# A change to a kernel

A Trainium2 kernel in raw Bass. Each change is traced through the code before it is run; then its result is given, and at the end why.

## The inputs

From the reference program:

~~~python
D_MODEL = 1024
BATCH = 1
SEQ = 1024
DEPTH = 2
DEC_BATCH = 8
DEC_SEQ = 8
PAST_LEN = 1024
PAGE_SIZE = 128
N_MIXERS = 2
N_A_LAYERS = (DEPTH + 1) // 2
N_B_LAYERS = DEPTH // 2
P_DIM = 256
EPS = 1e-6
ROPE_THETA = 10000.0
CHUNK = 128
A_WIDTH = 2 * D_MODEL
A_GROUPS = 8
A_GROUP_DIM = A_WIDTH // A_GROUPS
N_HEADS = 8
HEAD_DIM = D_MODEL // N_HEADS
N_KV_HEADS = 2
B_WIDTH = N_HEADS * HEAD_DIM
KV_WIDTH = N_KV_HEADS * HEAD_DIM
IDX_HEADS = 8
IDX_DIM = 64
TOPK_MAX = 256
Q_BLOCK = 128
B_SPLITS = (B_WIDTH, KV_WIDTH, KV_WIDTH, IDX_HEADS * IDX_DIM, IDX_DIM, IDX_HEADS, B_WIDTH)
B_IN = sum(B_SPLITS)
kernel_name = 'hybrid_gmlp_dsa_decode_step'
_drawn_inputs = setup_inputs
def setup_inputs(seed: int = 0) -> dict:
    key = jax.random.key(seed)
    ks = jax.random.split(key, 24)
    n_pages = PAST_LEN // PAGE_SIZE
    n_pool = (DEC_BATCH * n_pages * 5) // 4
    nrm = lambda k, shape, scale=1.0: jax.random.normal(k, shape, jnp.float32) * scale
    page_table = jax.random.permutation(ks[5], n_pool)[:DEC_BATCH * n_pages].reshape(DEC_BATCH, n_pages).astype(jnp.int32)
    return {
        'x_prompt': nrm(ks[0], (BATCH, SEQ, D_MODEL)),
        'x_sample': nrm(ks[1], (DEC_BATCH, DEC_SEQ, D_MODEL)),
        'cache_k': nrm(ks[2], (n_pool, N_B_LAYERS, PAGE_SIZE, N_KV_HEADS, HEAD_DIM)),
        'cache_v': nrm(ks[3], (n_pool, N_B_LAYERS, PAGE_SIZE, N_KV_HEADS, HEAD_DIM)),
        'cache_ik': nrm(ks[4], (n_pool, N_B_LAYERS, PAGE_SIZE, IDX_DIM)),
        'page_table': page_table,
        'p_prompt': nrm(ks[6], (DEPTH, BATCH, SEQ, P_DIM)),
        'p_sample': nrm(ks[7], (DEPTH, DEC_BATCH, DEC_SEQ, P_DIM)),
        'g_norm': 1.0 + nrm(ks[8], (DEPTH, D_MODEL), 0.05),
        'w_in_a': nrm(ks[9], (N_A_LAYERS, D_MODEL, 3 * A_WIDTH), D_MODEL ** -0.5),
        'w_s_a': nrm(ks[10], (N_A_LAYERS, A_GROUPS, CHUNK, CHUNK), CHUNK ** -0.5),
        'b_s_a': 1.0 + nrm(ks[11], (N_A_LAYERS, A_GROUPS, CHUNK), 0.1),
        'g_v_a': 1.0 + nrm(ks[12], (N_A_LAYERS, A_WIDTH), 0.05),
        'w_out_a': nrm(ks[13], (N_A_LAYERS, A_WIDTH, D_MODEL), A_WIDTH ** -0.5),
        'w_in_b': nrm(ks[14], (N_B_LAYERS, D_MODEL, B_IN), D_MODEL ** -0.5),
        'g_q_b': 1.0 + nrm(ks[15], (N_B_LAYERS, HEAD_DIM), 0.05),
        'g_k_b': 1.0 + nrm(ks[16], (N_B_LAYERS, HEAD_DIM), 0.05),
        'g_ik_b': 1.0 + nrm(ks[17], (N_B_LAYERS, IDX_DIM), 0.05),
        'w_out_b': nrm(ks[18], (N_B_LAYERS, B_WIDTH, D_MODEL), B_WIDTH ** -0.5),
        'g_pe': 1.0 + nrm(ks[19], (DEPTH, D_MODEL), 0.05),
        'w_pe_gate': nrm(ks[20], (DEPTH, D_MODEL, D_MODEL), D_MODEL ** -0.5),
        'w_pe_proj': nrm(ks[21], (DEPTH, P_DIM, D_MODEL), P_DIM ** -0.5),
    }
def setup_inputs(seed=0):
    import zlib
    import numpy as np
    out = dict(_drawn_inputs(seed))
    spreads = {}
    factors = {'g_q_b': 8.0, 'g_pe': 5.063}
    for name, (base, spread) in spreads.items():
        noise = np.random.default_rng([zlib.crc32(name.encode()), seed]).standard_normal(out[name].shape)
        drawn = base * np.exp(spread * noise) if base else spread * noise
        out[name] = __import__('jax').numpy.asarray(drawn.astype(out[name].dtype))
    for name, factor in factors.items():
        out[name] = (out[name] * factor).astype(out[name].dtype)
    return out
~~~

## The kernel

This version passes the check below. Parts that the changes do not touch are left out, as marked.

~~~python
from contextlib import ExitStack
import numpy as np
import concourse.bass as bass
from concourse import mybir
F32 = mybir.dt.float32
F32R = mybir.dt.float32r
BF16 = mybir.dt.bfloat16
I32 = mybir.dt.int32
U32 = mybir.dt.uint32
ALU = mybir.AluOpType
ACT = mybir.ActivationFunctionType
AX = mybir.AxisListType
P = 128
D = 1024
KD = D // P
SEQ, DEC_B, DEC_T = 1024, 8, 8
NS = DEC_B * DEC_T
NT = NS + SEQ
TP = NT + 4
NC3 = TP // 3
# ... lines 21 to 29 left out
PAST = PAGE * NPAGE
NH, DH, NKV, REP = 8, 128, 2, 4
IH, ID = 8, 64
TOPK = 256
SLS = PAST + NS
# ... lines 35 to 37 left out
BANK = 512
# ... lines 39 to 41 left out
GROUPS = [(0, 576, 4, True, 2), (576, 512, 4, False, 1)]
# ... lines 43 to 47 left out
def tile_cols(j):
    return (0, NS) if j == 0 else (NS + CHUNK * (j - 1), CHUNK)
# ... lines 50 to 58 left out
class Turn:
    def __init__(self, sems, before):
        self.sems, self.before = sems, before
    def __getitem__(self, name):
        return self.sems[name]
    def at(self, name, value):
        return self.before[name] + value
# ... lines 66 to 68 left out
    def link(self, instruction):
        instruction.then_inc(self.sem, 1)
        self.n += 1
        self.eng.wait_ge(self.sem, self.i * self.per + self.n)
    def enter(self, i, per):
        self.i, self.per, self.at = i, per, self.n
# ... lines 75 to 78 left out
def hybrid_trunk(nc, x_prompt, x_sample, cache_k, cache_v, cache_ik, page_table, p_prompt, p_sample,
# ... lines 80 to 84 left out
    with ctx:
        def sem(name):
            return ctx.enter_context(nc.semaphore(name))
        at = [(nc.sbuf_base + 63) // 64 * 64]
# ... lines 89 to 102 left out
        ident = fixed("ident", [P, P])
        ones = fixed("ones", [P, P])
        gains = fixed("gains", [P, NGAIN])
        gn = gains[:, 0:2 * KD].rearrange("p (l f) -> p l f", l=2)
# ... lines 107 to 109 left out
        eps = fixed("eps", [P, 1])
        ss = fixed("ss", [P, 9])
        sv = fixed("sv", [P, 5])
        rv = fixed("rv", [P, 5])
        rx = fixed("rx", [P, 9])
# ... lines 115 to 119 left out
        rbc = fixed("rbc", [P, TP])
# ... lines 121 to 167 left out
        hhi = pl("hhi", [P, KD, TP], F32R)
        H1 = D0 + KD * TP * 4
        H2 = (END - KD * TP * 4) // 32 * 32
        hlo = nc.alloc_sbuf_tensor_at("hlo", [P, KD, TP], F32R, offset=H2)
# ... lines 172 to 181 left out
        hfb = pl("hfb", [P, 2, TP])
# ... lines 183 to 222 left out
        swp2, rbc2 = (nc.alloc_sbuf_tensor_at(n, [P, TP], F32, offset=H1 + q * ROW) for q, n in enumerate(("swp2", "rbc2")))
# ... lines 224 to 251 left out
        def old_probs(b):
            return Ps[:, b % 2 * BANK:(b % 2 + 1) * BANK]
        def new_probs(b):
            return rsb[0:NS, 2 + b % 2, 0:NS]
        pring = [swp, tq, sqt, rbc]
        NR = len(pring)
        hring = [sqt, rbc, swp, tq]
# ... lines 259 to 263 left out
        PS = ctx.enter_context(nc.psum_tensor("PS", [P, 8, BANK], F32))
        PSF = PS[:].rearrange("p b n -> p (b n)")
        def slot3(s):
            return PS[:, 3 * s:3 * s + 3, 0:NC3]
        GB, EB, SB = 4, 1, (0, 3, 7)
        gate_ps, embed_ps = PS[:, GB:GB + 3, 0:NC3], PS[:, EB:EB + 3, 0:NC3]
# ... lines 270 to 275 left out
        cst, cst_dma = sem("cst"), sem("cst_dma")
        dv, av, gv_ = sem("dv"), sem("av"), sem("gp_own")
        x_in = [sem(f"x_in{s}") for s in range(9)]
        x_tr, x_sq, x_ev, x_rt, x_dg = (sem(n) for n in ("x_tr", "x_sq", "x_ev", "x_rt", "x_dg"))
        x_g, x_hi, x_lo = sem("x_g"), sem("x_hi"), sem("x_lo")
        gn_in = sem("gn_in")
# ... lines 282 to 288 stand in the diff
                                           "yhi", "ylo", "xup")}
        sA = [Turn(gmlp, {n: g * {"vmm": 4 * NRND, "vlw": NRND, "vst": 5 * NRND, "vsq": 5 * NRND, "rv": 2,
                                  "xup": KD}.get(n, KA) for n in gmlp}) for g in range(2)]
        def v_tiles(g):
            return ([(4, NS)] if g == 0 else []) + [(c, P) for c in range(4)]
        def v_bank(g, r, t):
# ... lines 295 to 307 left out
        sG = [Turn(embed_sems, {n: l * {"pin": 32, "pein": 16, "ptr": 6, "phi": 6, "plo": 8}.get(n, KD)
                                for n in embed_sems}) for l in range(2)]
        stat, sq7 = sem("stat"), sem("sq7")
# ... lines 311 to 318 left out
        qq = {n: sem(f"qq_{n}") for n in ("swa", "t1d", "add", "st", "end", "rt")}
        kk_ = {n: sem(f"k_{n}") for n in ("swa", "t1d", "sum", "rt", "done", "vev", "st")}
# ... lines 321 to 324 left out
        ss_ = {n: sem(f"ss_{n}") for n in ("pre", "tr", "ev", "mm", "re", "sum", "wt", "cp", "ok")}
        cs_ok = sem("cs_ok")
        bit_thr, bit_cnt = sem("bit_thr"), sem("bit_cnt")
        def tried(kind, t):
            n = KV_TRIES.index((kind, t))
            return EARLY_BITS + n, 2 * EARLY_BITS + sum(2 if k == "pair" else 1 for k, _ in KV_TRIES[:n])
# ... lines 331 to 380 left out
        def gemm(pe, par, out, rhs_hi, rhs_lo, first=True, last=True, kwait=None, first_k=1, order=range(KD),
                 steps=range(KD)):
            for i in steps:
# ... lines 384 to 386 left out
                for n, (w, r) in enumerate(((whi, rhs_hi), (whi, rhs_lo), (wlo, rhs_hi))):
                    for o, (c0, cn) in out:
                        mm = nc.tensor.matmul(o, w[par][:, k, :], r(k, c0, cn),
                                              start=first and i == 0 and n == 0,
                                              stop=last and i == KD - 1 and n == 2)
            return mm
        def norm_pe(pe, s, cols):
            for c, (a, n) in enumerate(cols):
                if c >= 2:
                    pe.wait_ge(s["rt"], s.at("rt", c - 1))
                nc.tensor.matmul(PS[:, 6 + c % 2, 0:n], ones[:], acc[:, a:a + n],
                                 start=True, stop=True).then_inc(s["sum"], 1)
        def gate_sums(pe, s, layer):
            pe.wait_ge(stat, 2 if layer == 0 else 4)
            pe.wait_ge(sq7, (1, 3)[layer])
            for c, (a, n) in enumerate(ALL_COLS):
                nc.tensor.matmul(PS[:, SB[c], 0:n], ones[:], acc[:, a:a + n], start=True, stop=False)
                nc.tensor.matmul(PS[:, SB[c], 0:n], ones[:], sig[:, a:a + n],
                                 start=False, stop=True).then_inc(s["sum"], 1)
        def gate_roots(act, s):
            for c, (a, n) in enumerate(ALL_COLS):
                act.wait_ge(s["sum"], s.at("sum", c + 1))
                nc.scalar.activation(rbc[:, a:a + n], PS[:, SB[c], 0:n], ACT.Sqrt,
                                     bias=eps[:], scale=1.0 / D).then_inc(s["rt"], 1)
        def gate_hi(act, layer, k):
# ... lines 412 to 417 left out
            nc.scalar.activation(hhi[:, k, :], xT[:, k, :], ACT.Copy,
                                 scale=gp[:, layer, k:k + 1]).then_inc(nG[layer]["hi"], 1)
        def gate_lo(dve, layer, i):
# ... lines 421 to 426 left out
            nc.vector.scalar_tensor_tensor(hlo[:, k, :], xT[:, k, :], gp[:, layer, k:k + 1], hhi[:, k, :].bitcast(F32),
                                           ALU.mult, ALU.subtract).then_inc(nG[layer]["lo"], 1)
        def gate_square(act, layer):
            act.wait_ge(w_used, U_GATE[layer])
            if layer == 0:
                act.wait_ge(sA[1]["xup"], sA[1].at("xup", KD + 2))
            else:
                act.wait_ge(oy["xup"], KD + 2)
            nc.scalar.activation(sig[:], xT[:, KD - 1, :], ACT.Square).then_inc(sq7, 1)
# ... lines 436 to 462 stand in the diff
            nc.scalar.activation(hi(k), hf(k), ACT.Copy).then_inc(s["hi"], 1)
        def norm_inverse(dve, own, s, cols):
            for c, (a, n) in enumerate(cols):
                dve.wait_ge(s["rt"], s.at("rt", c + 1))
                own.link(nc.vector.reciprocal(rbc[:, a:a + n], rbc[:, a:a + n]))
        def norm_tile(dve, s, k, a, n, g, hf, hi, lo, r):
            if k < KD:
# ... lines 470 to 472 left out
                nc.vector.scalar_tensor_tensor(hf(k).rearrange("p (b n) -> p b n", n=w),
                                               xT[:, k, a:a + n].rearrange("p (b n) -> p b n", n=w), g(k), r,
                                               ALU.mult, ALU.mult).then_inc(s["hf"], 1)
            if k >= 1:
                dve.wait_ge(s["hi"], s.at("hi", k))
                dve.wait_ge(s["hf"], s.at("hf", k))
                nc.vector.tensor_tensor(lo(k - 1), hf(k - 1), hi(k - 1).bitcast(F32),
                                        ALU.subtract).then_inc(s["lo"], 1)
        def norm_dve(dve, own, s, cols, *tile):
            a, n = cols[0][0], sum(c[1] for c in cols)
# ... lines 483 to 497 stand in the diff
            for g in pages:
                page = eng.value_load(ptab[0:1, b * NPAGE + g:b * NPAGE + g + 1],
                                      min_val=0, max_val=cache_k.shape[0] - 1)
                eng.dma_start(dst(g), src[bass.ds(page, 1), 0].rearrange("a s g d -> s (a g d)")).then_inc(done, 16)
        def value_sem(b):
            if b < DEC_B - 2:
# ... lines 504 to 511 left out
        def _(sp):
# ... lines 513 to 516 left out
            def slab(w, row, col):
                return w[row:row + D, bass.ds(col, P)]
            def pair(w, col, i, ff):
                return w[:, bass.ds(col + 2 * P * i, 2 * P)][:, ff * P:(ff + 1) * P]
            def v_load(g, m):
# ... lines 522 to 524 left out
                src = w_in_a[0][2 * P * q:2 * P * (q + 1), AW + BANK * r:AW + BANK * (r + 1)]
                sp.dma_start(v_weight(wraw, m), src.rearrange("(k p) c -> p k c", p=P)).then_inc(w_raw[m % 2], 16)
            V_AFTER = {1: 0, 4: 1, 6: 2}
            for j in range(9):
                c0, n = tile_cols(j)
# ... lines 530 to 534 left out
            for g in range(2):
# ... lines 536 to 540 left out
                with sp.Fori(0, KD) as i:
                    for half in range(2):
                        unit(half, U_A[g] + 3 * KA + 2 * i + half, slab(w_out_a[0], half * D, i * P))
# ... lines 544 to 562 left out
            sp.wait_ge(nB["sum"], nB.at("sum", 2))
# ... lines 564 to 567 left out
            sp.wait_ge(nB["hf"], nB.at("hf", KD))
# ... lines 569 to 626 left out
        def _(pool):
            own = Tally(pool, gv_)
            nc.gpsimd.memset(ones[:], 1.0).then_inc(cst, 1)
            nc.gpsimd.memset(eps[:], EPS).then_inc(cst, 1)
            nc.gpsimd.memset(acc[:], 0.0).then_inc(cst, 1)
            nc.gpsimd.memset(xT[:, :, NT:TP], 0.0).then_inc(cst, 1)
            nc.gpsimd.memset(ss[:], 1.0).then_inc(cst, 1)
# ... lines 634 to 639 left out
            for row, src in ((0, g_pe.rearrange("l (f p) -> (l f) p", p=P)),
                             (2 * KD, g_v_a.rearrange("l (f p) -> (l f) p", p=P)),
                             (2 * KD + KA, g_q_b), (2 * KD + KA + 1, g_k_b)):
                pool.dma_start(more_rows[row:row + src.shape[0], :], src).then_inc(cst_dma, 16)
# ... lines 644 to 653 left out
            for g in range(2):
                c0, n, _, _, np_ = GROUPS[g]
# ... lines 656 to 668 left out
                pool.wait_ge(nA[g]["sum"], nA[g].at("sum", np_))
# ... lines 670 to 677 left out
            def gate_pool(layer, last):
                s, base = sG[layer], U_GATE[layer]
                pool.wait_ge(nG[layer]["sum"], nG[layer].at("sum", 3))
                own.link(nc.gpsimd.memset(acc[:], 0.0))
                nc.gpsimd.memset(pThi[:, :, NT:TP].bitcast(F32), 0.0).then_inc(s["plo"], 1)
                nc.gpsimd.memset(pTlo[:, :, NT:TP].bitcast(F32), 0.0).then_inc(s["plo"], 1)
# ... lines 684 to 745 left out
        def _(act):
# ... lines 747 to 755 left out
            def x_square(j):
# ... lines 757 to 760 left out
                nc.scalar.activation(sqdump[0:n, :], xtile(j)[0:n, :], ACT.Square,
                                     accum_out=ss[0:n, j:j + 1]).then_inc(x_sq, 1)
            def x_roots(j0, j1):
                act.wait_ge(x_sq, j1)
                nc.scalar.activation(rx[:, j0:j1], ss[:, j0:j1], ACT.Sqrt, bias=eps[:],
                                     scale=1.0 / D).then_inc(x_rt, 1)
            def early_copy(j):
                c0, n = tile_cols(j)
# ... lines 769 to 781 left out
            for g in range(2):
                c0, n, nch, has_s, np_ = GROUPS[g]
# ... lines 784 to 814 left out
                def r_copy(c):
                    a, m = group_cols(0)[c]
                    act.wait_ge(nA[0]["sum"], c + 1)
                    nc.scalar.activation(rbc[:, a:a + m], PS[:, 7, 0:m], ACT.Copy).then_inc(x_ev, 1)
                def v_square(r, t):
                    c, rows = tiles[t]
# ... lines 821 to 824 left out
                    nc.scalar.activation(vdump[0:rows].rearrange("p (f d) -> p f d", d=P),
                                         v_raw[0:rows, 4 * r:4 * r + 4, c * P:(c + 1) * P], ACT.Square,
                                         accum_out=vsum[0:rows, c, r:r + 1]).then_inc(s["vsq"], 1)
                for r in range(NRND):
                    if has_s:
                        v_done(act, g, r, 0)
                        if r == 0:
                            act.wait_ge(x_dg, 2)
                        else:
                            act.wait_ge(s["vst"], s.at("vst", nt * (r - 1) + 1))
                        nc.scalar.activation(vlow[:], PS[NS:P, v_bank(g, r, 0), :], ACT.Copy,
                                             scale=rxs[NS:P, 0:1]).then_inc(s["vlw"], 1)
# ... lines 837 to 840 left out
                    for m in range(6, 9) if r < NRND - 1 else ():
# ... lines 842 to 844 left out
                        if g == 0 and r == 2:
                            for k in range(3 * (m - 6), min(3 * (m - 5), KD)):
                                norm_hi(act, nA[0], k, *group_hi(0))
                act.wait_ge(s["rv"], s.at("rv", 1))
                nc.scalar.activation(rv[:], sv[:], ACT.Sqrt, bias=eps[:], scale=1.0 / AW).then_inc(s["rv"], 1)
# ... lines 850 to 863 left out
                for f in range(KD):
# ... lines 865 to 867 left out
                    if g == 0:
                        norm_hi(act, nA[1], f, *group_hi(1))
# ... lines 870 to 901 left out
                        for ff in range(2):
                            tile(i, ff)
            def store_tile(f):
                act.wait_ge(y_ev, 3 * f + 4)
                act.dma_start(y_sample.rearrange("b t d -> (b t) d")[:, f * P:(f + 1) * P],
                              ystage[0:NS, f % 2, 0, :]).then_inc(y_st[f % 2], 16)
# ... lines 908 to 918 stand in the diff
                        last = nc.scalar.activation(as3(dst[a:a + size, :]), slot3(slot)[b:b + size], ACT.Copy,
                                                    scale=1.0 if scale is None else scale[b:b + size])
                return last
            split_unit(U_IQ + 1)
            act.wait_ge(w_used, U_IK + 1)
            nc.scalar.activation(as3(sqt[0:ID, :]), slot3(0)[0:ID], ACT.Square).then_inc(kk_["swa"], 1)
            for q in range(2):
                nc.scalar.activation(as3(ikT[ID * q:ID * q + ID, :]), slot3(0)[0:ID], ACT.Copy, scale=gqk[0:ID, 2:3])
                for a, b in ((0, ID // 2), (ID // 2, 0)):
                    nc.scalar.activation(as3(swp[ID * q + a:ID * q + a + ID // 2, :]), slot3(0)[b:b + ID // 2],
                                         ACT.Copy, scale=gqk[b:b + ID // 2, 2:3])
            nc.scalar.activation(as3(iwT[:]), slot3(0)[ID:ID + IH], ACT.Copy).then_inc(kk_["swa"], 1)
            def roots(n, dim, root=rbc):
                for c, (a, m) in enumerate(ALL_COLS):
                    act.wait_ge(kk_["sum"], 3 * n + c + 1)
                    nc.scalar.activation(root[:, a:a + m], PS[:, 6 + c % 2, 0:m], ACT.Sqrt, bias=eps[:],
                                         scale=1.0 / dim).then_inc(kk_["rt"], 1)
# ... lines 936 to 945 left out
            def score_relu(m):
                b, c, h = SCORES[m]
                n = min(BANK, (b + 1) * P - c * BANK)
# ... lines 949 to 954 left out
            def pair_counts(thr_n, cnt_n):
                act.wait_ge(bit_thr, thr_n + 1)
                for j, b in enumerate(ABLK):
                    act.wait_ge(bit_cnt, cnt_n + j)
                    nc.scalar.activation(admp[:, 0:(b + 1) * P], area(b), ACT.Sign, bias=thr[:, b - 2:b - 1],
                                         scale=-1.0, accum_out=cnt[:, b - 2:b - 1]).then_inc(bit_cnt, 1)
            def sample_count():
                nc.scalar.activation(admp[0:NS, 0:SLS], scs[:], ACT.Sign, bias=thr[0:NS, 6:7], scale=-1.0,
# ... lines 963 to 977 left out
            def ikT_evac(b):
                act.wait_ge(ss_["tr"], b + 1)
                if b >= 2:
                    act.wait_ge(ss_["mm"], b - 1)
# ... lines 982 to 995 left out
            for b in range(DEC_B):
                if 1 <= b < DEC_B - 1:
                    ikT_evac(b + 1)
                act.wait_ge(ss_["mm"], b + 1)
                if b >= 2:
                    act.wait_ge(ss_["sum"], b - 1)
# ... lines 1002 to 1007 left out
            act.wait_ge(ss_["sum"], DEC_B)
            nc.scalar.activation(scs[:], PSF[0:NS, 0:SLS], ACT.Copy).then_inc(ss_["cp"], 1)
# ... lines 1010 to 1018 left out
            def value_heads(g):
# ... lines 1020 to 1022 left out
                else:
                    act.wait_ge(kk_["sum"], 9)
# ... lines 1025 to 1035 left out
            act.wait_ge(kk_["sum"], 6)
# ... lines 1037 to 1064 left out
            for f in range(KD):
# ... lines 1066 to 1073 left out
                if f == 1:
                    act.wait_ge(qq["end"], 1)
                    for rows, j in ((NS, slice(0, 1)), (P, slice(1, 9))):
                        nc.scalar.activation(qs[0:rows, j, :], PS[0:rows, 7, 0:9 * NH].rearrange("p (j h) -> p j h", h=NH)[:, j],
                                             ACT.Sqrt, bias=eps[0:rows], scale=1.0 / DH).then_inc(qq["rt"], 1)
                for t in range(Q_BITS + 2 * f, min(Q_BITS + 2 * f + 2, JOINT)):
                    joint_counts(t)
            def heads_out(i, j):
                b, g = i // NKV, i % NKV
                c0 = tile_cols(1 + b)[0]
# ... lines 1084 to 1096 left out
            for n, (b, h) in enumerate(STEPS):
                w = (b + 1) * P
                act.wait_ge(at_["nb"], n + 1)
                nc.scalar.activation(hring[n % NR][:, 0:w], hring[n % NR][:, 0:w], ACT.Exp, bias=anb[:, n:n + 1],
                                     scale=qs[:, 1 + b, h:h + 1], accum_out=asm[:, n:n + 1]).then_inc(at_["ex"], 1)
# ... lines 1102 to 1109 left out
            nc.scalar.activation(nqcol[:], PS[:, 6, 0:DEC_B], ACT.Copy, scale=-1.0).then_inc(sa["qc"], 1)
            def kT_evac(b):
# ... lines 1112 to 1114 left out
                for g in range(1 if b < 2 else NKV):
                    nc.scalar.activation(kTb[:, g, :], PSF[:, (4 * (b > 0) + 2 * g) * BANK:(4 * (b > 0) + 2 * g + 2) * BANK], ACT.Copy).then_inc(sa["ke"], 1)
            def exponents(b):
# ... lines 1118 to 1122 left out
                nc.scalar.activation(new_probs(b), new_logits[:, b * NS:(b + 1) * NS], ACT.Exp, bias=snb[0:NS, b:b + 1],
                                     scale=qcol[0:NS, b:b + 1], accum_out=ssn[:, 0, b:b + 1]).then_inc(sa["ex"], 1)
            def new_logits_out(half):
                act.wait_ge(sa["qc"], 3 + 2 * half)
                part = slice(BANK // 2 * half, BANK // 2 * (half + 1))
                nc.scalar.activation(new_logits[:, part], PS[0:NS, (7, 3)[half], part], ACT.Copy).then_inc(sa["qc"], 1)
# ... lines 1129 to 1135 left out
            for b in range(DEC_B):
# ... lines 1137 to 1145 left out
                if b == DEC_B - 3:
                    act.wait_ge(oy["pre"], 1)
                    nc.scalar.activation(hhi[:, 0, NS:TP], qT[:, 0, NS:TP], ACT.Copy).then_inc(oy["pre"], 1)
            act.wait_ge(sa["pv"], DEC_B - 2)
            split_unit(U_O + 1)
            for f in range(KD):
                act.wait_ge(oy["y"], f + 1)
                cols = slice(0, NS if f == 0 else TP)
                nc.scalar.activation(hhi[:, f, cols], qT[:, f, cols], ACT.Copy).then_inc(oy["hi"], 1)
# ... lines 1155 to 1161 left out
        def _(dve):
# ... lines 1163 to 1170 left out
            dve.sem_inc(qq["add"], 1)
            dve.sem_inc(oy["xup"], 2)
            dve.wait_ge(cst, 8)
            def early_scale(j):
                c0, n = tile_cols(j)
# ... lines 1176 to 1197 left out
            def x_diagonals(t, j0, j1):
# ... lines 1199 to 1201 left out
                c0, m = tile_cols(j)[0], j1 - j
                if j0 == 0:
                    nc.vector.tensor_copy(rxs[NS:P, :], rx[0:NS, 0:1])
                    nc.vector.tensor_scalar(acc[0:NS, 0:NS], ident[0:NS, 0:NS], rx[0:NS, 0:1], None,
                                            ALU.mult).then_inc(x_dg, 1)
                nc.vector.tensor_tensor(acc[:, c0:c0 + m * P].rearrange("p (j t) -> p j t", t=P),
                                        ident[:].unsqueeze(1).broadcast_to((P, m, P)),
                                        rx[:, j:j1].unsqueeze(2).broadcast_to((P, m, P)), ALU.mult).then_inc(x_dg, 1)
# ... lines 1210 to 1215 left out
            for g in range(2):
                c0, n, nch, has_s, np_ = GROUPS[g]
# ... lines 1218 to 1236 left out
                def late_copy(n):
                    j, h = LATE[n]
                    c0 = tile_cols(j)[0]
# ... lines 1240 to 1273 left out
                with dve.Fori(0, KA // 2) as i:
                    own.enter(i, 4)
                    for ff in range(2):
                        f = 2 * i + ff
                        for c in range(nch + has_s):
                            rows = P if c < nch else NS
# ... lines 1280 to 1310 left out
                if g == 0:
                    dve.wait_ge(nA[1]["sum"], nA[1].at("sum", GROUPS[1][4]))
                for f in range(KD + 1):
                    if g == 0:
                        norm_tile(dve, nA[1], f, *GROUPS[1][0:2], *group_tile(1))
                    if f < KD:
                        dve.wait_ge(w_used, U_A[g] + 3 * KA + 2 * f + 2)
                        x = xT[:, f, c0:c0 + n].rearrange("p (b n) -> p b n", b=np_)
# ... lines 1319 to 1322 left out
            def gate_dve(layer, last):
# ... lines 1324 to 1326 left out
                norm_inverse(dve, own, nG[layer], ALL_COLS)
# ... lines 1328 to 1331 left out
                def tile(i, ff):
# ... lines 1333 to 1335 left out
                    nc.vector.tensor_tensor(as3(tg), gate_ps, as3(rbc[:]), ALU.mult).then_inc(s["tg"], 1)
# ... lines 1337 to 1356 left out
            def evac_out(f):
                if f >= 2:
                    dve.wait_ge(y_st[f % 2], 32 * (f // 2))
                for m in range(3):
                    dve.wait_ge(y_tr, 3 * f + m + 1)
                    if m < 2:
                        nc.vector.tensor_copy(ystage[:, f % 2, 1 + 4 * m:5 + 4 * m, :],
                                              PS[:, OUT_BANK[m], :].rearrange("p (j d) -> p j d", d=P)).then_inc(y_ev, 1)
# ... lines 1365 to 1372 stand in the diff
            def rotate_front(s, used, f, slot, cs, g):
                dve.wait_ge(w_used, used + 1)
                dve.wait_ge(s["add"], f + 1)
                if g is None:
                    t = nc.vector.tensor_tensor(as3(tq[:]), slot3(slot), as3(cs[:]), ALU.mult)
                else:
# ... lines 1379 to 1384 left out
                nc.vector.scalar_tensor_tensor(dst, tq[:], 1.0, swp[:], ALU.mult, ALU.add).then_inc(s["add"], 1)
# ... lines 1386 to 1390 left out
            dve.sem_inc(iq["add"], 1)
# ... lines 1392 to 1400 left out
                nc.vector.tensor_tensor(iqT[:, f, :], tq[:], turned[:], ALU.add).then_inc(iq["add"], 1)
# ... lines 1402 to 1405 left out
            dve.wait_ge(kk_["rt"], 3)
            own.link(nc.vector.reciprocal(rbc[:], rbc[:]))
            nc.vector.tensor_tensor(ikT[:], ikT[:], rbc[:], ALU.mult).then_inc(kk_["done"], 1)
# ... lines 1409 to 1420 left out
            idv = ident[0:NS, 0:NS].rearrange("p (b t) -> p b t", t=DEC_T).unsqueeze(2)
            nc.vector.tensor_copy(repb[:].rearrange("p b (h t) -> p b h t", t=DEC_T),
                                  idv.broadcast_to((NS, DEC_B, NH, DEC_T))).then_inc(ss_["pre"], 1)
# ... lines 1424 to 1429 left out
            for q in range(2):
                last = nc.vector.tensor_tensor(
                    sbT[:, :, 32 * q:32 * q + 32].rearrange("p b (r t) -> p b r t", t=DEC_T),
                    idv.broadcast_to((NS, DEC_B, IH // 2, DEC_T)),
# ... lines 1434 to 1459 left out
            def count(group, op, against):
                rows, cols, areas = group
# ... lines 1462 to 1576 left out
            def k_norm(g, root):
                dve.wait_ge(kk_["rt"], 6 + 3 * g)
# ... lines 1579 to 1624 left out
            def head_scales():
                dve.wait_ge(qq["rt"], 2)
# ... lines 1627 to 1773 left out
            def gate_sample(f):
                gate_z(f, slice(0, NS)).then_inc(oy["y"], 1)
# ... lines 1776 to 1778 left out
            for f in range(KD):
                dve.wait_ge(oy["y"], f + 1)
                dve.wait_ge(oy["hi"], f + 1)
                low_part(f, slice(0, NS if f == 0 else TP)).then_inc(oy["lo"], 1)
# ... lines 1783 to 1793 left out
        def _(pe):
# ... lines 1795 to 1804 left out
            for j in range(5):
# ... lines 1806 to 1808 left out
                if j == 0:
                    pe.wait_ge(gn_in, 16)
                    nc.tensor.transpose(PS[:, 7, 0:2 * KD], grows, ident[0:2 * KD, 0:2 * KD]).then_inc(x_tr, 1)
            pe.wait_ge(cst_dma, 16 * 6)
            pe.wait_ge(x_g, 1)
            nc.tensor.transpose(PS[:, 7, 0:MORE], more_rows, ident[0:MORE, 0:MORE]).then_inc(x_tr, 1)
            for g in range(2):
                c0, n, nch, has_s, np_ = GROUPS[g]
# ... lines 1817 to 1828 left out
                def v_unit(m):
                    r, q = m // NRND, m % NRND
                    pe.wait_ge(w_lo, U_A[g] + m + 1)
                    for t, (c, rows) in enumerate(tiles):
# ... lines 1833 to 1841 left out
                        for kk in range(2):
# ... lines 1843 to 1853 left out
                            for i, (x, w) in enumerate(products):
                                mm = nc.tensor.matmul(out, x, w, start=k == 0 and i == 0,
                                                      stop=k == KD - 1 and i == len(products) - 1)
                        if q == NRND - 1 and t < len(tiles) - 1:
                            mm.then_inc(s["vmm"], 1)
                    mm.then_inc(w_used, 1)
# ... lines 1860 to 1868 left out
                def r_spread(c):
# ... lines 1870 to 1872 left out
                    else:
                        pe.wait_ge(x_dg, 2)
                        pe.wait_ge(x_g, 5 + len(LATE))
                    nc.tensor.matmul(PS[:, 7, 0:m], ones[:], acc[:, a:a + m], start=True, stop=True).then_inc(nA[0]["sum"], 1)
# ... lines 1877 to 1901 left out
                with pe.Fori(0, KA // 2) as i:
                    for ff in range(2):
# ... lines 1904 to 1916 left out
                        for c in range(nch):
                            mm = nc.tensor.matmul(PS[:, 4, c * P:(c + 1) * P], vs[:, c * P:(c + 1) * P],
                                                  wsT[:, bass.ds(i, 1), :].rearrange("p o t -> p (o t)"),
                                                  start=True, stop=True)
                        if has_s:
                            mm = nc.tensor.matmul(PS[:, 5, 0:NS], vs[0:NS, 4 * P:5 * P],
                                                  wsbd[:, bass.ds(i, 1), :].rearrange("p o t -> p (o t)"),
                                                  start=True, stop=True)
                        mm.then_inc(s["mix"], 1)
                if g == 0:
                    pe.wait_ge(x_dg, 3)
# ... lines 1928 to 1939 left out
            def gate_pe(layer, last):
                s, base = sG[layer], U_GATE[layer]
                def p_transposes():
                    pe.wait_ge(s["pin"], s.at("pin", 32))
                    pe.wait_ge(nG[layer]["rt"], nG[layer].at("rt", 3))
                    for kk, m, bank, q0, _, _ in PIECES_P:
                        for j in (range(1 + 4 * m, 5 + 4 * m) if m < 2 else (0,)):
                            rows = NS if j == 0 else P
# ... lines 1948 to 1972 left out
                def embed(f):
# ... lines 1974 to 1977 left out
                    for k in range(2):
                        for n, (w, r) in enumerate(((pehi, pThi), (pehi, pTlo), (pelo, pThi))):
                            for m in range(3):
                                mm = nc.tensor.matmul(PS[:, EB + m, 0:NC3], w[:, k, :],
                                                      r[:, k, m * NC3:(m + 1) * NC3],
                                                      start=k == 0 and n == 0, stop=k == 1 and n == 2)
                    mm.then_inc(s["pe"], 1)
                def transpose_out(f, ff):
                    pe.wait_ge(s["xup"], s.at("xup", f + 2))
                    for m in range(3):
                        pe.wait_ge(y_ev, 3 * f + 1 + m // 2)
                        for q in range(4 if m < 2 else 1):
                            c0, _ = tile_cols(1 + 4 * m + q if m < 2 else 0)
                            tr = nc.tensor.transpose(PS[:, OUT_BANK[m], q * P:(q + 1) * P], xo[:, ff, c0:c0 + P],
                                                     ident[:])
# ... lines 1993 to 2014 left out
            THREE = [(m * NC3, NC3) for m in range(3)]
            def full_unit(u, par, kwait=None, first_k=1, within=()):
                pe.wait_ge(w_lo, u + 1)
                at, done = [k for k, _ in within] + [KD], 0
                for i, stop in enumerate(at):
                    mm = gemm(pe, par, [(PS[:, 3 * par + m, 0:NC3], c) for m, c in enumerate(THREE)],
                              lambda k, a, m: hhi[:, k, a:a + m], lambda k, a, m: hlo[:, k, a:a + m],
                              kwait=kwait, first_k=first_k, steps=range(done, stop))
                    done = stop
# ... lines 2024 to 2031 stand in the diff
                if c == 0:
                    pe.wait_ge(kk_["swa"], 2 * n + 1)
                    if n == 1:
                        pe.wait_ge(tt_ev, 3)
                if n == 2 and c < 2:
                    pe.wait_ge(kk_["rt"], (6, 5)[c])
                if c == 2:
                    pe.wait_ge(kk_["rt"], 3 * n + 1)
                nc.tensor.matmul(PS[:, 6 + c % 2, 0:m], ones[0:rows, :], sqt[0:rows, a:a + m],
                                 start=True, stop=True).then_inc(kk_["sum"], 1)
            def head_sums(n, rows):
                for c in range(3):
                    head_sum(n, rows, c)
            def token_part(n, src, rows, m):
                if 3 * n + m >= 2:
                    pe.wait_ge(tt_ev, 3 * n + (1 if m == 2 else 0))
                for q in range(4 if m < 2 else 1):
                    c0, cn = tile_cols(1 + 4 * m + q if m < 2 else 0)
                    tr = nc.tensor.transpose(PS[0:cn, 6 + m % 2, q * rows:(q + 1) * rows], src(c0, cn),
                                             ident[0:rows, 0:rows])
                tr.then_inc(tt_tr, 1)
            def tokens(n, src, rows):
                for m in range(3):
                    token_part(n, src, rows, m)
            def index_key_tokens(m):
                pe.wait_ge(kk_["done"], 1)
                pe.wait_ge(kk_["rt"], 3)
                token_part(0, lambda a, n: ikT[0:ID, a:a + n], ID, m)
            def index_weights():
                pe.wait_ge(tt_ev, 3)
                for j in range(9):
                    c0, cn = tile_cols(j)
                    tr = nc.tensor.transpose(PS[0:cn, 7, j * IH:(j + 1) * IH], iwT[:, c0:c0 + cn], ident[0:IH, 0:IH])
# ... lines 2065 to 2068 left out
            full_unit(U_IK, 0, nB["lo"], nB.at("lo", 1))
# ... lines 2070 to 2076 left out
            for m, (b, c, h) in enumerate(SCORES):
                n = min(BANK, (b + 1) * P - c * BANK)
                p0 = ID * (h % 2)
                c0 = tile_cols(1 + b)[0]
# ... lines 2081 to 2089 left out
                nc.tensor.matmul(PS[:, (m + 3) % 8, 0:n], iqT[p0:p0 + ID, h // 2, c0:c0 + P],
                                 ikT[p0:p0 + ID, NS + c * BANK:NS + c * BANK + n], start=True,
# ... lines 2092 to 2103 left out
            def index_logits(b):
# ... lines 2105 to 2107 left out
                for q in range(2):
                    mm = nc.tensor.matmul(PS[0:NS, 3 + 2 * (b % 2) + q, :], iqb[ID * q:ID * q + ID, b, :],
                                          ikTb[b % 2][ID * q:ID * q + ID, :], start=True, stop=True)
                mm.then_inc(ss_["mm"], 1)
            def weigh(b):
                pe.wait_ge(ss_["re"], b + 1)
                for q in range(2):
                    mm = nc.tensor.matmul(PS[0:NS, q, :], sbw[ID * q:ID * q + ID, b, :], rels[ID * q:ID * q + ID, b % 2, :],
                                          start=b == 0, stop=b == DEC_B - 1)
                mm.then_inc(ss_["sum"], 1)
# ... lines 2118 to 2123 left out
            for b in range(DEC_B):
                mm = nc.tensor.matmul(PS[0:NS, 6, b * NS:(b + 1) * NS], iqb[0:ID, b, :], ikT[0:ID, 0:NS], start=True, stop=True)
            mm.then_inc(ss_["wt"], 1)
# ... lines 2127 to 2144 left out
            def key_tokens(g, m):
                pe.wait_ge(kk_["done"], 2 + g)
                pe.wait_ge(kk_["rt"], 9)
# ... lines 2148 to 2171 left out
            def q_sums(f, part):
                if part == 0:
                    pe.wait_ge(qq["swa"], f + 3)
                for j in range(3 * part, 3 * part + 3):
                    c0, cn = tile_cols(j)
                    mm = nc.tensor.matmul(PS[0:cn, 7, bass.ds(f + NH * j, 1)], sqt[:, c0:c0 + cn], ones[:, 0:1],
                                          start=True, stop=True)
                if part == 2:
                    mm.then_inc(qq["st"], 1)
# ... lines 2181 to 2202 left out
            def logits(n):
                b, h = STEPS[n]
                w, c0 = (b + 1) * P, tile_cols(1 + b)[0]
                if n >= 2:
                    pe.wait_ge(at_["mx"], n - 1)
                for a in range(0, w, BANK):
                    m = min(BANK, w - a)
                    mm = nc.tensor.matmul(PS[:, logit_bank(n) + a // BANK, 0:m], qT[:, h, c0:c0 + P],
                                          kT[:, h // REP, NS + a:NS + a + m], start=True, stop=True)
                mm.then_inc(at_["s"], 1)
# ... lines 2213 to 2215 left out
            pe.wait_ge(qq["rt"], 2)
# ... lines 2217 to 2225 left out
            def pair_out(p):
# ... lines 2227 to 2231 left out
                for q in range(r, r + 2):
                    for k in range(b + 1):
                        mm = nc.tensor.matmul(PS[:, 6 + i % 2, q * DH:(q + 1) * DH], PTs[:, k, q, :],
                                              vtok[:, 1 + k, g * DH:(g + 1) * DH], start=k == 0, stop=k == b)
                mm.then_inc(at_["pv"], 1)
# ... lines 2237 to 2277 left out
            for q in range(2):
                mm = nc.tensor.matmul(PS[NS * q:NS * q + NS, 6, 0:DEC_B], qa8[:].rearrange("p h t -> p (h t)"), bd8[:],
                                      start=True, stop=True)
            mm.then_inc(sa["qc"], 1)
            def sample_logits(b):
# ... lines 2283 to 2290 left out
                for q in range(2):
                    mm = nc.tensor.matmul(halves[q], repb[:, b, :], keep[:, q * BANK:(q + 1) * BANK], start=False, stop=True)
                mm.then_inc(sa["s"], 1)
            def new_key_logits(samples):
# ... lines 2295 to 2299 left out
                mm.then_inc(sa["qc"], 1)
            def sample_turn(b):
# ... lines 2302 to 2307 left out
                nc.tensor.transpose(PS[0:NS, 5, 0:NS], new_probs(b), ident[0:NS, 0:NS]).then_inc(sa["tr"], 1)
# ... lines 2309 to 2374 left out
~~~

## The check

Each version is built for the chip and then run in the instruction-level simulator with its race detector on. The run must end, and the outputs must be finite and agree with the reference within bounds. A version can fail by a data race, a semaphore race, a deadlock, NaN or inf, wrong values, a read of memory that it has not written, or a refusal by the build. The simulator fills memory that was never written with NaN and refuses most reads of bytes that still belong to an earlier tile.

## Change 1, to the kernel above

~~~diff
--- before.py
+++ after.py
@@ -282,7 +282,7 @@
         ws_in, ws_tr, ws_ev, bd_in, gvb_in = (sem(n) for n in
                                                      ("ws_in", "ws_tr", "ws_ev", "bd_in", "gvb_in"))
         norm = {n: sem(f"norm_{n}") for n in ("sum", "rt", "hf", "hi", "lo")}
-        turns = [Turn(norm, {"sum": (0, 2, 3, 6, 8)[t], "rt": (0, 0, 0, 3, 4)[t], "hf": KD * (0, 1, 2, 2, 3)[t],
+        turns = [Turn(norm, {"sum": (0, 2, 3, 6, 9)[t], "rt": (0, 0, 0, 3, 4)[t], "hf": KD * (0, 1, 2, 2, 3)[t],
                              "hi": KD * t, "lo": KD * t}) for t in range(5)]
         nA, nG, nB = turns[0:2], [turns[2], turns[4]], turns[3]
         gmlp = {n: sem(f"A_{n}") for n in ("vmm", "vlw", "vst", "vsq", "rv", "vs", "mix", "mt", "sz", "ut",
@@ -436,27 +436,36 @@
         def sparse_square(act):
             act.wait_ge(sG[0]["xup"], sG[0].at("xup", KD + 1))
             nc.scalar.activation(sig[:], xT[:, KD - 1, :], ACT.Square).then_inc(sq7, 1)
-        def strip_sums(pe, s):
+        def token_sums(pe, s):
             pe.wait_ge(stat, 3)
             for part, squares in enumerate((acc, sig)):
                 if part:
                     pe.wait_ge(sq7, 2)
-                for c, (a, n) in enumerate(ALL_COLS):
-                    mm = nc.tensor.matmul(PS[STRIP * c:STRIP * c + STRIP, 0, 0:n], ones[:, 0:STRIP], squares[:, a:a + n],
-                                          start=part == 0, stop=part == 1)
-            mm.then_inc(s["sum"], 1)
-        def strip_roots(act, s):
-            act.wait_ge(s["sum"], s.at("sum", 1))
-            nc.scalar.activation(rbc[0:3 * STRIP, 0:NC3], PS[0:3 * STRIP, 0, 0:NC3], ACT.Sqrt, bias=eps[0:3 * STRIP],
-                                 scale=1.0 / D).then_inc(s["rt"], 1)
-        def strip_inverse(dve, s):
+                for j in range(9):
+                    c0, cn = tile_cols(j)
+                    mm = nc.tensor.matmul(PS[0:cn, part, j:j + 1], squares[:, c0:c0 + cn], ones[:, 0:1],
+                                          start=True, stop=True)
+                mm.then_inc(s["sum"], 1)
+        def token_roots(act, s):
+            act.wait_ge(x_dg, 4)
+            for rows, cols in ((NS, slice(0, 1)), (P, slice(1, 9))):
+                root = nc.scalar.activation(rx[0:rows, cols], rx[0:rows, cols], ACT.Sqrt, bias=eps[0:rows], scale=1.0 / D)
+            root.then_inc(s["rt"], 1)
+        def token_inverse(dve, own, s):
+            dve.wait_ge(s["sum"], s.at("sum", 1))
+            own.link(nc.vector.tensor_copy(rx[:], PS[:, 0, 0:9]))
+            dve.wait_ge(s["sum"], s.at("sum", 2))
+            nc.vector.tensor_tensor(rx[:], PS[:, 1, 0:9], rx[:], ALU.add).then_inc(x_dg, 1)
             dve.wait_ge(s["rt"], s.at("rt", 1))
-            nc.vector.reciprocal(rbc[0:3 * STRIP, 0:NC3], rbc[0:3 * STRIP, 0:NC3]).then_inc(x_dg, 1)
-        def strip_spread(pe, s):
-            pe.wait_ge(x_dg, 4)
-            for c, (a, n) in enumerate(ALL_COLS):
-                row = slice(STRIP * c, STRIP * c + 1)
-                mm = nc.tensor.matmul(PS[:, 5 + c, 0:n], ones[row, :], rbc[row, 0:n], start=True, stop=True)
+            nc.vector.reciprocal(rx[:], rx[:]).then_inc(x_dg, 1)
+        RINV = 5 * BANK - NS
+        r_inv = PSF[:, RINV:RINV + NT].rearrange("p (b n) -> p b n", b=1)
+        def token_spread(pe, s):
+            pe.wait_ge(x_dg, 5)
+            for j in range(9):
+                c0, cn = tile_cols(j)
+                mm = nc.tensor.matmul(PSF[:, RINV + c0:RINV + c0 + cn], rx[0:cn, j:j + 1].broadcast_to((cn, P)),
+                                      ident[0:cn, 0:cn], start=True, stop=True)
             mm.then_inc(s["sum"], 1)
         def norm_hi(act, s, k, hi, hf):
             act.wait_ge(s["hf"], s.at("hf", k + 1))
@@ -483,15 +492,14 @@
             if s in nA:
                 dve.wait_ge(s["sum"], s.at("sum", 2))
             else:
-                strip_inverse(dve, s)
-                dve.wait_ge(s["sum"], s.at("sum", 2))
+                token_inverse(dve, own, s)
+                dve.wait_ge(s["sum"], s.at("sum", 3))
             for k in range(KD + 1):
                 norm_tile(dve, s, k, a, n, *tile)
         def group_cols(g):
             c0, n, _, _, np_ = GROUPS[g]
             return [(c0 + n // np_ * m, n // np_) for m in range(np_)]
         ALL_COLS = [(NC3 * c, NC3) for c in range(3)]
-        STRIP = 32
         PIECES_P = [(kk, m, ((1, 2, 3), (0, 7, 3))[kk][m], NS * kk if m == 2 else 0, *(((NS, 512), (NS + 512, 512), (0, NS))[m]))
                     for kk in range(2) for m in range(3)]
         def sample_pages(eng, dst, src, b, done, pages=range(NPAGE)):
@@ -908,11 +916,12 @@
                 act.dma_start(y_prompt[0, :, f * P:(f + 1) * P].rearrange("(j p) d -> p j d", p=P),
                               ystage[:, f % 2, 1:9, :]).then_inc(y_st[f % 2], 16)
             gate_act(0, False)
+            nc.scalar.activation(ss[:, 0:1], eps[:], ACT.Sqrt)
             sparse_square(act)
-            strip_roots(act, nB)
+            token_roots(act, nB)
             split_unit(U_IK + 1)
             for k in range(KD):
-                norm_hi(act, nB, k, lambda k: hhi[:, k, :], lambda k: hfb[:, k % 2, :])
+                norm_hi(act, nB, k, lambda k: hhi[:, k, 0:NT], lambda k: hfb[:, k % 2, 0:NT])
             def swap(dst, slot, size, scale, n=P):
                 for p0 in range(0, n, 2 * size):
                     for a, b in ((p0, p0 + size), (p0 + size, p0)):
@@ -1365,8 +1374,8 @@
                     else:
                         nc.vector.tensor_copy(ystage[0:NS, f % 2, 0, :], PS[0:NS, OUT_BANK[m], 0:P]).then_inc(y_ev, 1)
             gate_dve(0, False)
-            norm_dve(dve, own, nB, ALL_COLS, lambda k: gn[:, 1, k:k + 1],
-                     lambda k: hfb[:, k % 2, :], lambda k: hhi[:, k, :], lambda k: hlo[:, k, :], PS[:, 5:8, 0:NC3])
+            norm_dve(dve, own, nB, [(0, NT)], lambda k: gn[:, 1, k:k + 1], lambda k: hfb[:, k % 2, 0:NT],
+                     lambda k: hhi[:, k, 0:NT], lambda k: hlo[:, k, 0:NT], r_inv)
             def rotate(s, used, f, slot, dst, cs, sn, g):
                 rotate_front(s, used, f, slot, cs, g)
                 rotate_back(s, f, dst, sn)
@@ -2024,8 +2033,8 @@
                     if i < len(within):
                         within[i][1]()
                 mm.then_inc(w_used, 1)
-            strip_sums(pe, nB)
-            strip_spread(pe, nB)
+            token_sums(pe, nB)
+            token_spread(pe, nB)
             pe.wait_ge(sG[0]["t"], sG[0].at("t", KD + 1))
             def head_sum(n, rows, c):
                 a, m = ALL_COLS[c]
~~~

### Trace

1. Hunks in order.
 - `turns`: the "sum" base of turn 4 goes from 8 to 9.
 - `strip_*` becomes `token_*`. Sums go to banks 0 and 1, columns 0..8. `rx` replaces `rbc`. `x_dg` gets two increments. The spread goes to banks 4..6 through `RINV`.
 - `norm_dve` calls `token_inverse` and waits for sum 3. `STRIP` is removed.
 - ACT gains a Sqrt into `ss[:, 0:1]`, calls `token_roots`, and `norm_hi` covers `0:NT`.
 - DVE's norm runs over `[(0, NT)]` with `r_inv`. PE calls the new functions.

2. Count of "sum". Turn 3 (nB) has base 6. In `token_sums` the `mm.then_inc(s["sum"], 1)` sits inside `for part`, so part 0 gives 7 and part 1 gives 8. `token_spread` gives 9. DVE waits for 7, 8 and, in `norm_dve`, `at("sum", 3)` = 9. Turn 4 starts from 9. All agree. "rt": the increment is on the last `root` only, 3 to 4, and turn 4's base is 4. Agrees.

3. Count of `x_dg`. `x_diagonals` with j0 == 0 gives 2, and PE's `pe.wait_ge(x_dg, 3)` shows one more. The old single reciprocal reached 4, so the base is 3. Now the add gives 4, awaited by ACT, and the reciprocal gives 5, awaited by PE. Each value has one DVE source in order.

4. SP's `sp.wait_ge(nB["sum"], nB.at("sum", 2))` is unchanged, but its meaning moved. Before, 2 meant that the spread was done; now it means that the second sums are done. Could SP then overwrite something still in use? The lines after it are left out. What the norm reads between sum 2 and sum 3 is `rx`, `ident`, `eps` and PSUM. The `acc` and `sig` reads are finished at 2. `rbc`, which the old spread still read until its own increment, is no longer touched by this norm; its last reader is the gate's `as3(rbc[:])` multiply, ahead of the last xup, which sq7 2 implies. So a load over `acc`, `sig` or `rbc` stays ordered.

5. Sums, by hand. j=0: c0=0, cn=64; stationary `squares[:, 0:64]`, moving `ones[:, 0:1]`, out PS[0:64, part, 0]. j=4: c0=448, cn=128, column 4. j=8: c0=960, end 1088, column 8. K=128. Each matmul has start=True; the Trainium skill's PSUM page says that this clears bits over the bank, not data, so earlier columns survive, and no group accumulates over two matmuls because the two parts use separate banks.

6. Are banks 0 and 1 free? Bank 0 was the old strip bank under the same `stat` wait. Bank 1 is new and belongs to `embed_ps` (banks 1..3). Part 1 waits for sq7 ≥ 2, given by `sparse_square`, which waits for xup KD+1. The square reads the updated last tile of xT, which needs the last embed product, so bank 1 was read before. The exact gate lines are left out, but `transpose_out`'s wait `f + 2` matches KD+1 as the last tile's update.

7. DVE reads `PS[:, 0, 0:9]` over 128 partitions, while column 0 was written only on rows 0..63. Are rows 64..127 never written? `gate_sums` wrote `PS[:, SB[0], 0:n]` with SB[0]=0, all partitions, and embed wrote `PS[:, EB + m, 0:NC3]`, bank 1, column 0 included. So the bytes are old but finite. They reach rx[64:128, 0]. ACT takes the root only of rows 0:64 in column 0, so no root of a negative number occurs. The reciprocal there is of a stale finite sum; an exact zero is the only way to inf, and it is improbable. The spread reads `rx[0:cn, j:j+1]` with cn=64 for j=0, so none of it is used.

8. Dependencies on `rx`. The copy goes through `own.link`, which waits for its own completion before the add reads rx. The add has one PSUM and one SBUF input, which is legal. ACT waits for x_dg 4; its two roots run in order on a strict FIFO queue and the second increments rt. DVE waits for rt before the reciprocal, and PE waits for 5. Older readers of rx (`x_diagonals` among them) are on DVE itself, with `own.link` waits after them. Link's number comes from Tally's own count, so an added link shifts only that count.

9. Spread. RINV = 2560 − 64 = 2496. j=0 writes 2496..2559, bank 4 columns 448..511. j=1 starts at 2560, bank 5 column 0. j=4 ends at 3071, the end of bank 5. j=5 starts bank 6; j=8 ends at 3583. No matmul crosses a bank. out[m, n] = sum over k of rx[k, j]·ident[k, n] = rx[n, j], the same on all 128 rows: right. The stationary operand has step 0 along the free dimension, an element step the encoding can carry. It is fp32, so the fast weight load's conditions do not arise.

10. Bank 4 in place of bank 7: its last user is `gate_ps`, read by DVE's tg multiply. The spread waits for x_dg 5, which DVE issues after `gate_dve(0)`. Ordered. Later, `full_unit(U_IK, 0, ...)` writes banks 0..2 after `token_spread` in PE's queue, and x_dg 5 follows both DVE reads there. `head_sum` uses bank 6 after all eight hf tiles, through kk_ "swa", which follows the whole unit. Units with parity 1 (banks 3..5) come after that unit too.

11. `norm_tile` with r_inv [128, 1, 1088]: a=0, n=1088. The definition of `w` is left out; the three-bank form before needed 364 and the shape of `r` would give it, so 1088 with b=1 fits. The PSUM read spans three banks in one instruction, as before; only `r` is in PSUM.

12. Columns 1088..1091 of hhi and hlo are no longer written here, yet `full_unit` reads THREE up to 1092. Who writes them? `gate_hi` writes `hhi[:, k, :]` and `gate_lo` writes `hlo[:, k, :]` for layer 0, full TP, from xT whose pad is memset to 0. They hold zeros. Should another tensor lie over them in between, it is not visible, and gate gemms read both until the end of that phase. A matmul keeps columns apart, so pads cannot touch real tokens.

13. The added `activation(ss[:, 0:1], eps[:], ACT.Sqrt)` writes a column whose printed readers (`x_roots`) are on ACT, earlier. Harmless, since ACT has in between waited for `x_dg` 2, which DVE raises only after the first `x_roots` is complete. No ring of waits: ACT's sq7 precedes its x_dg wait, PE's sums precede its x_dg wait, and DVE's waits follow those.

14. Weighing: counts, banks and operands agree; no certain fault remains. The riskiest new access is the part 1 write into bank 1 over `embed_ps`, closed by `pe.wait_ge(sq7, 2)` behind `sG[0].at("xup", KD + 1)`. What remains open is the unseen SP load after sum 2 and unseen uses of `STRIP`. The forecast is a pass.

Verdict before the run: it passes the check (chance of passing: 86 in 100).

### Result

The version passed the check. It also gave the right result on a Trainium2 chip.

## Why change 1 passed

A near version failed with a data race:

~~~text
PsumBankConflict: PSUM bank conflict (core 0): PE WRITE(PS) and the earlier Activation READ(PS) both use PSUM bank 0, partitions 0-31, and nothing orders them: the earlier instruction is Activation instruction #899 and engine PE is only synchronized with Activation instructions through #897.
Prior Instruction I-5746 : ACT Activation wait:S[norm_sum]>=9 out=[dt.float32@rbc_64_set:[[1092, 128], [1, 364]]] in=[dt.float32@PS_set:[[4096, 128], [1, 364]], dt.float32@eps_52_set:[[1, 128], [1, 1]], 0.0009765625, 0] func=ActivationFunctionType.Sqrt  update:S[norm_rt]++1
[cut]
~~~

From that version to this one:

~~~diff
--- before.py
+++ after.py
@@ -283,5 +283,5 @@
                                                      ("ws_in", "ws_tr", "ws_ev", "bd_in", "gvb_in"))
         norm = {n: sem(f"norm_{n}") for n in ("sum", "rt", "hf", "hi", "lo")}
-        turns = [Turn(norm, {"sum": (0, 2, 3, 6, 8)[t], "rt": (0, 0, 0, 3, 4)[t], "hf": KD * (0, 1, 2, 2, 3)[t],
+        turns = [Turn(norm, {"sum": (0, 2, 3, 6, 9)[t], "rt": (0, 0, 0, 3, 4)[t], "hf": KD * (0, 1, 2, 2, 3)[t],
                              "hi": KD * t, "lo": KD * t}) for t in range(5)]
         nA, nG, nB = turns[0:2], [turns[2], turns[4]], turns[3]
~~~

The shared `norm` semaphore could most easily have broken. `token_sums` increments "sum" once per `part` and `token_spread` once more, so nB takes 7, 8 and 9 from its base of 6; the old strips took two. The next turn, `nG[1]`, must therefore start at 9, and `"sum": (0, 2, 3, 6, 9)[t]` says so. In `gate_roots` ACT then waits for 10 before it reads bank 0, and by the code's order of increments that tenth one comes from layer 1's `gate_sums`.

The near version kept 8. Its message shows the Sqrt with `wait:S[norm_sum]>=9`, reading 364 columns at the start of `PS` into `rbc`: the first pass of `gate_roots` with base 8. Nine is already reached by `token_spread`, so ACT may read bank 0 before layer 1's sums are there, and nothing orders PE's write against that read. The PE instruction is not named; it is likely layer 1's sum, which `gate_sums` writes to bank 0.

The deciding rule is in the code: the base of a turn in `norm` must equal all earlier increments of that semaphore. The message adds the bank conflict, which the skill's PSUM page also describes as a hardware error.

The trace in hindsight. Step 2 decided it: it counted 7, 8 and 9 and set turn 4's start at 9, though it did not follow that base into `gate_roots`, where a wrong value would have shown. The simulator's pass settles there the doubts about bank 1 in step 6 and the SP wait in step 4; the chip run gave the right result too. Steps 4, 6, 11 and 12 rested partly on left-out lines: the SP load, the embed waits, `w`, and what may lie over the pad columns.

To carry over. When a change alters how often one turn increments a semaphore shared by several turns, recount the base of every later turn and follow it to that turn's first wait.
